# Transformer layer: gated LRU, mLSTM, ALiBi attention, cross-attention, final RMS norm

A Trainium2 kernel in Tile, and a series of changes to it. Each change is traced through the code, then its result is given.

The kernel streams 176 weight chunks from `ws` through `nc.sync` into the four-buffer `raw` tag; `split` turns each into a high and a low F32R part on ScalarE and VectorE, and `mm` adds three TensorE products per block into a PSUM accumulator of the `accp` pool. The input `xT` is staged in blocks and split the same way into `ah` and `al` tiles. Most work between the projections (LRU, mLSTM, attention, cross-attention, norms) is written as generators on `queue`, and `step()`, called after each `mm(i)` and twice while i < 8, advances the first one that is queued. `tc.manual_schedule()` is entered, so each engine and the `nc.sync` queue take their work in the order in which the code writes it, and Tile adds the semaphores and the slot waits. A tile therefore gets its slot only when the earlier holder's readers, which stand in those same queues, have finished.

## The inputs

The reference program's inputs, by name, type and shape:

~~~text
x: float32 [1, 256, 2048]
mem: float32 [1, 256, 2048]
mix_norm_g: float32 [1, 2048]
w_in: float32 [1, 2048, 6408]
lru_conv_w: float32 [1, 4, 512]
lru_conv_b: float32 [1, 512]
lru_wa: float32 [1, 4, 128, 128]
lru_ba: float32 [1, 512]
lru_wx: float32 [1, 4, 128, 128]
lru_bx: float32 [1, 512]
lru_lambda: float32 [1, 512]
ml_conv_w: float32 [1, 4, 768]
ml_conv_b: float32 [1, 768]
ml_wq: float32 [1, 192, 4, 4]
ml_wk: float32 [1, 192, 4, 4]
ml_wv: float32 [1, 192, 4, 4]
ml_bi: float32 [1, 4]
ml_bf: float32 [1, 4]
ml_norm_g: float32 [1, 768]
w_out: float32 [1, 2048, 2048]
xa_norm_g: float32 [1, 2048]
mem_norm_g: float32 [1, 2048]
xa_wq: float32 [1, 2048, 512]
xa_wkv: float32 [1, 2048, 1024]
xa_wo: float32 [1, 512, 2048]
final_norm_g: float32 [2048]
~~~

## The kernel

This version passes the check below.

~~~python
from collections import deque
from contextlib import ExitStack
import concourse.bass as bass
import concourse.tile as tile
from concourse import mybir
from concourse._compat import with_exitstack
from concourse.masks import make_identity
F32 = mybir.dt.float32
F32R = mybir.dt.float32r
AF = mybir.ActivationFunctionType
OP = mybir.AluOpType
AX = mybir.AxisListType
PSUM = bass.MemoryType.PSUM
T = 256
D = 2048
NK = D // 128
ML_DH = 192
RMS_EPS = 1e-6
LN_EPS = 1e-5
SLOPES = [0.25, 0.0625, 0.015625, 0.00390625, 0.5, 0.125]
DH_SCALE = 128 ** -0.5
ML_SCALE = ML_DH ** -0.5
O_LX, O_LZ, O_U, O_O, O_Z, O_IF, O_Q, O_K, O_V, O_MZ = (
    0, 512, 1024, 1792, 2560, 3328, 3336, 4104, 4872, 5640)
def _cols(*starts):
    return [(s, 128) for s in starts]
def _t(off, *tiles):
    return [off + 128 * i for i in tiles]
GROUPS = [
    ("lx", "w_in", "W", "x", _cols(*_t(O_LX, 0, 1, 2, 3))),
    ("u0", "w_in", "W", "x", _cols(*_t(O_U, 0, 1, 2, 3))),
    ("u1", "w_in", "W", "x", _cols(*_t(O_U, 4, 5), *_t(O_LZ, 0, 1))),
    ("o0", "w_in", "X", "x", [(O_O, 384), (O_IF, 8)]),
    ("o1", "w_in", "X", "x", [(O_O + 384, 384)]),
    ("q0", "w_in", "W", "x", _cols(*_t(O_LZ, 2, 3), *_t(O_Q, 0, 1))),
    ("q1", "w_in", "W", "x", _cols(*_t(O_Q, 2, 3, 4, 5))),
    ("k0", "w_in", "W", "x", _cols(*_t(O_K, 0, 1, 2, 3))),
    ("k1", "w_in", "W", "x", _cols(*_t(O_K, 4, 5), *_t(O_Z, 0, 1))),
    ("v0", "w_in", "X", "x", [(O_V, 384)]),
    ("v1", "w_in", "X", "x", [(O_V + 384, 384)]),
    ("z0", "w_in", "W", "x", _cols(*_t(O_Z, 2, 3, 4, 5))),
    ("z1", "w_in", "W", "x", _cols(*_t(O_MZ, 0, 1, 2, 3))),
    ("z2", "w_in", "W", "x", _cols(*_t(O_MZ, 4, 5))),
    ("out0", "w_out", "X", "y", [(0, 512)]),
    ("out1", "w_out", "X", "y", [(512, 512)]),
    ("out2", "w_out", "X", "y", [(1024, 512)]),
    ("out3", "w_out", "X", "y", [(1536, 512)]),
    ("ck", "xa_wkv", "W", "m", _cols(0, 128, 256, 384)),
    ("cq", "xa_wq", "X", "h", [(0, 512)]),
    ("cv", "xa_wkv", "X", "m", [(512, 512)]),
    ("wo0", "xa_wo", "X", "c", [(0, 512)]),
    ("wo1", "xa_wo", "X", "c", [(512, 512)]),
    ("wo2", "xa_wo", "X", "c", [(1024, 512)]),
    ("wo3", "xa_wo", "X", "c", [(1536, 512)]),
]
VEC = [("mix_g", 16), ("xa_g", 16), ("mem_g", 16), ("cw", 16), ("cb", 4), ("ba", 4), ("bx", 4),
       ("lam", 4), ("mcw", 24), ("mcb", 6), ("ng", 6), ("wq", 24), ("wk", 24), ("wv", 24), ("bif", 8)]
VO = {}
_n = 0
for _name, _w in VEC:
    VO[_name] = _n
    _n += _w
NV = _n
def _chunks():
    out, off = [], 0
    for g, (name, mat, kind, act, cols) in enumerate(GROUPS):
        n = sum(c for _, c in cols)
        nk = 4 if mat == "xa_wo" else NK
        for j in range(nk // 2):
            out.append((g, j, n, off))
            off += 2 * 128 * n
    return out, off
CHUNKS, WS_SIZE = _chunks()
@with_exitstack
def kernel_body(ctx: ExitStack, tc: tile.TileContext, xT, memT, x, mem, ws, vec_d, lw_d, fg_d, out):
    nc = tc.nc
    V, S, P, G = nc.vector, nc.scalar, nc.tensor, nc.gpsimd
    cst = ctx.enter_context(tc.tile_pool(name="cst", bufs=1))
    acts = ctx.enter_context(tc.tile_pool(name="acts", bufs=16))
    wraw = ctx.enter_context(tc.tile_pool(name="wraw", bufs=4))
    whl = ctx.enter_context(tc.tile_pool(name="whl", bufs=6))
    stage = ctx.enter_context(tc.tile_pool(name="stage", bufs=2))
    wk = ctx.enter_context(tc.tile_pool(name="wk", bufs=1))
    bdp = ctx.enter_context(tc.tile_pool(name="bdp", bufs=2))
    sm = ctx.enter_context(tc.tile_pool(name="sm", bufs=1))
    accp = ctx.enter_context(tc.tile_pool(name="accp", bufs=2, space=PSUM))
    psp = ctx.enter_context(tc.tile_pool(name="psp", bufs=4, space=PSUM))
    ctx.enter_context(tc.manual_schedule())
    RAW_BUFS, SPLIT_AHEAD = 4, 4
    nps = [0]
    def ps():
        nps[0] += 1
        return psp.tile([128, 512], F32, tag="ps", name=f"ps{nps[0]}")
    def big(tag, *shape):
        n = 1
        for s in shape:
            n *= s
        t = wk.tile([128, 1556], F32, tag=f"w{tag}", name=f"w{tag}")
        v = t[:, :n]
        if len(shape) == 2:
            v = v.rearrange("p (a b) -> p a b", a=shape[0])
        elif len(shape) == 3:
            v = v.rearrange("p (a b c) -> p a b c", a=shape[0], b=shape[1])
        return v
    def small(name, *shape):
        t = sm.tile([128, *shape], F32, name=name, tag=name)
        return t
    def tt(out, a, b, op):
        V.tensor_tensor(out, a, b, op)
    def stt(out, a, s, b, op0, op1):
        V.scalar_tensor_tensor(out, a, s, b, op0=op0, op1=op1)
    raw, hi_w, lo_w = {}, {}, {}
    vec = cst.tile([128, NV], F32, name="vec")
    def vc(name, i, n=1):
        return vec[:, VO[name] + i:VO[name] + i + n]
    def load(i):
        if i >= len(CHUNKS):
            return
        g, j, n, off = CHUNKS[i]
        r = wraw.tile([128, 1024], F32, tag="raw", name=f"raw{i}")
        raw[i] = r
        nc.sync.dma_start(r[:, :2 * n], bass.AP(tensor=ws.tensor, offset=ws.offset + off,
                                                ap=[[2 * n, 128], [1, 2 * n]]))
    def split(i):
        if i >= len(CHUNKS):
            return
        g, j, n, off = CHUNKS[i]
        r = raw.pop(i)
        h = whl.tile([128, 1024], F32R, tag="wh", name=f"wh{i}")
        l = whl.tile([128, 1024], F32R, tag="wl", name=f"wl{i}")
        if GROUPS[g][0] == "cq":
            for kk in range(2):
                sl = slice(kk * n, (kk + 1) * n)
                gk = vc("xa_g", 2 * j + kk)
                S.activation(h[:, sl], r[:, sl], AF.Copy, scale=gk)
                stt(l[:, sl], r[:, sl], gk, h[:, sl].bitcast(F32), OP.mult, OP.subtract)
        else:
            S.activation(h[:, :2 * n], r[:, :2 * n], AF.Copy)
            tt(l[:, :2 * n], r[:, :2 * n], h[:, :2 * n].bitcast(F32), OP.subtract)
        hi_w[i], lo_w[i] = h, l
    act_hi = {"x": [None] * 8, "y": [None] * 8, "m": [None] * 8, "h": [None] * 8, "c": [None] * 2}
    act_lo = {"x": [None] * 8, "y": [None] * 8, "m": [None] * 8, "h": [None] * 8, "c": [None] * 2}
    def act_pair(which, j):
        h = acts.tile([128, 512], F32R, tag="ah", name=f"ah_{which}{j}")
        l = acts.tile([128, 512], F32R, tag="al", name=f"al_{which}{j}")
        act_hi[which][j], act_lo[which][j] = h, l
        return h, l
    staged = {}
    def stage_load(which, src, j):
        if which == "x":
            if j % 3 == 0:
                staged["big"] = big(5 + j // 3, 3, 2, 256)
            t = staged["big"][:, j % 3]
        else:
            t = stage.tile([128, 2, 256], F32, tag="st", name=f"st_{which}{j}")
        staged[which, j] = t
        nc.sync.dma_start(t, src[:, 2 * j:2 * j + 2, :])
    def stage_split(which, gname, j):
        t = staged.pop((which, j))
        h, l = act_pair(which, j)
        for kk in range(2):
            sl = slice(kk * 256, kk * 256 + 256)
            gk = vc(gname, 2 * j + kk)
            S.activation(h[:, sl], t[:, kk, :], AF.Copy, scale=gk)
            stt(l[:, sl], t[:, kk, :], gk, h[:, sl].bitcast(F32), OP.mult, OP.subtract)
    def split_pair(which, j, src):
        h, l = act_pair(which, j)
        S.activation(h, src, AF.Copy)
        tt(l, src, h.bitcast(F32), OP.subtract)
    acc = {}
    def mm(i):
        g, j, n, off = CHUNKS[i]
        name, mat, kind, act, cols = GROUPS[g]
        h, l = hi_w.pop(i), lo_w.pop(i)
        if j == 0:
            acc[g] = accp.tile([128, 2, 512], F32, tag="acc", name=f"acc_{name}")
        a = acc[g]
        xh, xl = act_hi[act][j], act_lo[act][j]
        for kk in range(2):
            first = j == 0 and kk == 0
            last = j == 7 and kk == 1
            if kind == "W":
                mv_h, mv_l = xh[:, kk * 256:kk * 256 + 256], xl[:, kk * 256:kk * 256 + 256]
                for m in range(n // 128):
                    o = a[:, m // 2, (m % 2) * 256:(m % 2) * 256 + 256]
                    sl = slice(kk * n + m * 128, kk * n + m * 128 + 128)
                    P.matmul(o, h[:, sl], mv_h, start=first and m % 2 == 0, stop=False, skip_group_check=True)
                    P.matmul(o, h[:, sl], mv_l, start=False, stop=False, skip_group_check=True)
                    P.matmul(o, l[:, sl], mv_h, start=False, stop=last, skip_group_check=True)
            else:
                mh, ml = h[:, kk * n:kk * n + n], l[:, kk * n:kk * n + n]
                for t in range(2):
                    o = a[:, t, :n]
                    sl = slice(kk * 256 + t * 128, kk * 256 + t * 128 + 128)
                    P.matmul(o, xh[:, sl], mh, start=first, stop=False)
                    P.matmul(o, xh[:, sl], ml, start=False, stop=False)
                    P.matmul(o, xl[:, sl], mh, start=False, stop=last)
    for j in range(2):
        stage_load("x", xT, j)
        if j == 0:
            nc.sync.dma_start(vec, vec_d)
        load(j)
    stage_load("x", xT, 2)
    load(2)
    ident = cst.tile([128, 128], F32, name="ident")
    make_identity(nc, ident)
    ones = cst.tile([128, 256], F32, name="ones")
    V.memset(ones, 1.0)
    lw = big(9, 8, 128)
    def iota_dist(tile_ap, base):
        n = tile_ap.shape[-1]
        G.iota(tile_ap, pattern=[[-1, n]], base=base, channel_multiplier=1, allow_small_or_imprecise_dtypes=True)
        G.affine_select(tile_ap, tile_ap, pattern=[[-1, n]], compare_op=OP.is_ge, fill=1e32, base=base,
                        channel_multiplier=1)
    cmask = small("mask", 384)
    dmask = cst.tile([128, 32, 4], F32, name="dmask")
    bd = {}
    def expand(name):
        t = bdp.tile([128, 6, 128], F32, name=f"bd_{name}", tag="bd")
        bd[name] = t
        for c in range(6):
            G.tensor_tensor(t[:, c, :].rearrange("p (b o) -> p b o", o=4), dmask,
                            vc(name, 4 * c, 4)[:, None, :].to_broadcast([128, 32, 4]), OP.mult)
    def late_consts():
        G.memset(cmask, 0.0)
        for sl, n in ((slice(0, 256), 256), (slice(256, 384), 128)):
            G.affine_select(cmask[:, sl], cmask[:, sl], pattern=[[1, n]], compare_op=OP.is_ge, fill=-1e30, base=0,
                            channel_multiplier=-1)
        G.memset(dmask, 1.0)
        G.affine_select(dmask, dmask, pattern=[[-4, 32], [0, 4]], compare_op=OP.is_ge, fill=0.0, base=0,
                        channel_multiplier=1)
        G.affine_select(dmask, dmask, pattern=[[4, 32], [0, 4]], compare_op=OP.is_ge, fill=0.0, base=3,
                        channel_multiplier=-1)
        expand("wq")
        expand("wk")
    half = small("half", 8)
    V.memset(half, -0.5)
    def rstd_of(out_t, ssq, n, eps):
        V.tensor_scalar(out_t, ssq, 1.0 / n, eps, op0=OP.mult, op1=OP.add)
        w = out_t.shape[-1]
        G.tensor_tensor(out_t, out_t, half[:, :w], OP.pow)
    def log1p(out_t, e, name):
        n = e.shape[-1]
        s, q, s2 = small(name + "_s", n), small(name + "_q", n), small(name + "_s2", n)
        V.tensor_scalar(q, e, 2.0, None, op0=OP.add)
        V.reciprocal(q, q)
        tt(s, e, q, OP.mult)
        tt(s2, s, s, OP.mult)
        V.tensor_scalar(q, s2, 1.0 / 15.0, None, op0=OP.mult)
        for c in (13, 11, 9, 7, 5, 3):
            stt(q, q, 1.0 / c, s2, OP.add, OP.mult)
        stt(q, q, 1.0, s, OP.add, OP.mult)
        V.tensor_scalar(out_t, q, 2.0, None, op0=OP.mult)
    sp8, nsp8 = small("sp8", 4), small("nsp8", 4)
    def softplus_lam():
        lam = vc("lam", 0, 4)
        e, m = small("sp_e", 4), small("sp_m", 4)
        stt(e, lam, -1.0, lam, OP.mult, OP.max)
        S.activation(e, e, AF.Exp, scale=-1.0)
        log1p(sp8, e, "sp")
        V.tensor_scalar(m, lam, -1.0, 0.0, op0=OP.mult, op1=OP.max)
        tt(sp8, sp8, m, OP.add)
        V.tensor_scalar(sp8, sp8, 8.0, None, op0=OP.mult)
        V.tensor_scalar(nsp8, sp8, -1.0, None, op0=OP.mult)
    rstd = {}
    rrow = {}
    def stats(which, src, tags):
        ssq = small(f"ssq_{which}", 2, 2)
        tiles = []
        for t in range(2):
            for hf in range(2):
                p = big(tags[2 * t + hf], 1024)
                nc.sync.dma_start(p, src[t * 128:t * 128 + 128, hf * 1024:hf * 1024 + 1024])
                tiles.append((t, hf, p))
        if which == "m":
            yield
        for t, hf, p in tiles:
            S.activation(p, p, AF.Square, accum_out=ssq[:, t, hf:hf + 1])
            yield
        r = small(f"rstd_{which}", 2)
        rstd[which] = r
        tt(r, ssq[:, :, 0], ssq[:, :, 1], OP.add)
        rstd_of(r, r, D, RMS_EPS)
        yield
        d = small("yt", 512)[:, :256].rearrange("p (a b) -> p a b", a=2)
        for t in range(2):
            V.tensor_scalar(d[:, t, :], ident, r[:, t:t + 1], None, op0=OP.mult)
        yield
        p = ps()
        P.matmul(p[:, :256], ones[:, :128], d.rearrange("p a b -> p (a b)"), start=True, stop=True)
        rr = small("rrow", 256)
        rrow[which] = rr
        S.activation(rr, p[:, :256], AF.Copy)
    def rb(which):
        return rrow[which][:, None, :].to_broadcast([128, 2, 256])
    def bank(a, b):
        return a[:, b, :].rearrange("p (a b) -> p a b", a=2)
    L = {}
    def lru_evac(a):
        xp = big(1, 4, 259)
        L["xp"] = xp
        V.memset(xp[:, :, 0:3], 0.0)
        for b in range(2):
            tt(xp[:, 2 * b:2 * b + 2, 3:259], bank(a, b), rb("x"), OP.mult)
        yield
    def lru_core():
        xp = L["xp"]
        xc = big(2, 4, 256)
        for c in range(4):
            S.activation(xc[:, c, :], xp[:, c, 0:256], AF.Identity, scale=vc("cw", 4 * c), bias=vc("cb", c))
            for j in range(1, 4):
                stt(xc[:, c, :], xp[:, c, j:j + 256], vc("cw", 4 * c + j), xc[:, c, :], OP.mult, OP.add)
            yield
        r, ig = big(3, 4, 256), big(4, 4, 256)
        for c in range(4):
            p = ps()
            P.matmul(p[:, :256], lw[:, c, :], xc[:, c, :], start=True, stop=True)
            P.matmul(p[:, 256:], lw[:, 4 + c, :], xc[:, c, :], start=True, stop=True)
            S.activation(r[:, c, :], p[:, :256], AF.Sigmoid, bias=vc("ba", c))
            S.activation(ig[:, c, :], p[:, 256:], AF.Sigmoid, bias=vc("bx", c))
            yield
        aa, th = big(5, 4, 256), big(6, 4, 256)
        for c in range(4):
            S.activation(aa[:, c, :], r[:, c, :], AF.Exp, scale=nsp8[:, c:c + 1])
            S.activation(th[:, c, :], r[:, c, :], AF.Tanh, scale=sp8[:, c:c + 1])
            if c % 2:
                yield
        tt(r, aa, aa, OP.mult)
        yield
        stt(th, r, 1.0, th, OP.add, OP.mult)
        yield
        S.activation(th, th, AF.Sqrt)
        tt(ig, ig, xc, OP.mult)
        yield
        tt(ig, th, ig, OP.mult)
        yield
        for c in range(4):
            V.tensor_tensor_scan(r[:, c, :], aa[:, c, :], ig[:, c, :], 0.0, op0=OP.mult, op1=OP.add)
        L["h"] = r
        yield
    def silu_evac(dst, a, b):
        tt(dst, bank(a, b), rb("x"), OP.mult)
        S.activation(dst, dst, AF.Silu)
    def lru_z(a, b, c):
        if c == 0:
            L["sz"] = big(1, 4, 256)
        silu_evac(L["sz"][:, c:c + 2, :], a, b)
        yield
    def lru_y():
        for j in range(2):
            yt = small("yt", 512)
            tt(yt, L["h"][:, 2 * j:2 * j + 2, :].rearrange("p a b -> p (a b)"),
               L["sz"][:, 2 * j:2 * j + 2, :].rearrange("p a b -> p (a b)"), OP.mult)
            split_pair("y", j, yt)
            yield
    M = {}
    def u_evac(a, b, c):
        if c == 0:
            M["u"] = big(7, 6, 259)
            V.memset(M["u"][:, :, 0:3], 0.0)
        tt(M["u"][:, c:c + 2, 3:259], bank(a, b), rb("x"), OP.mult)
        yield
    def ml_conv():
        u, uc = M["u"], big(8, 6, 256)
        M["uc"] = uc
        for c in range(6):
            S.activation(uc[:, c, :], u[:, c, 0:256], AF.Identity, scale=vc("mcw", 4 * c), bias=vc("mcb", c))
            for j in range(1, 4):
                stt(uc[:, c, :], u[:, c, j:j + 256], vc("mcw", 4 * c + j), uc[:, c, :], OP.mult, OP.add)
            yield
        for c in range(0, 6, 2):
            S.activation(uc[:, c:c + 2, :], uc[:, c:c + 2, :], AF.Silu)
        yield
    def o_evac(a, part):
        if part == 0:
            M["o"] = big(9, 2, 768)
            M["if"] = small("if", 2, 8)
            for t in range(2):
                stt(M["if"][:, t, :], a[:, t, 384:392], rstd["x"][:, t:t + 1], vc("bif", 0, 8), OP.mult, OP.add)
        for t in range(2):
            S.activation(M["o"][:, t, part * 384:part * 384 + 384], a[:, t, :384], AF.Sigmoid,
                         scale=rstd["x"][:, t:t + 1])
        yield
    def ml_gates():
        iff = M["if"]
        lf, e = small("lf", 8), small("lf_e", 8)
        f = iff[:, :, 4:8]
        e3 = e.rearrange("p (a b) -> p a b", a=2)
        lf3 = lf.rearrange("p (a b) -> p a b", a=2)
        stt(e3, f, -1.0, f, OP.mult, OP.max)
        S.activation(e, e, AF.Exp, scale=-1.0)
        log1p(lf, e, "lf")
        stt(lf3, f, 0.0, lf3, OP.min, OP.subtract)
        w = big(6, 6, 256)[:4]
        sel = w[:, 4:6, :].rearrange("p a (b c) -> p (a b) c", b=2)
        M["sel"] = sel
        G.memset(sel, 1.0)
        for h in range(4):
            G.affine_select(sel[:, h, :], sel[:, h, :], pattern=[[0, 128]], compare_op=OP.is_equal, fill=0.0,
                            base=-h, channel_multiplier=1)
        yield
        p = ps()
        for t in range(2):
            P.transpose(p[:4, t * 128:t * 128 + 128], lf3[:, t, :], ident)
            P.transpose(p[:4, 256 + t * 128:256 + t * 128 + 128], iff[:, t, 0:4], ident)
        cb, av, cm, ncm = (w[:, i, :] for i in range(4))
        V.tensor_tensor_scan(cb, ones[:4, :], p[:4, 0:256], 0.0, op0=OP.mult, op1=OP.add)
        tt(av, p[:4, 256:512], cb, OP.subtract)
        V.tensor_tensor_scan(cm, ones[:4, :], av, 0.0, op0=OP.mult, op1=OP.max)
        V.tensor_scalar(ncm, cm, -1.0, None, op0=OP.mult)
        tt(cb, ncm, cb, OP.subtract)
        M["ncm"] = ncm
        yield
        p = ps()
        for t in range(2):
            P.transpose(p[:, t * 8:t * 8 + 4], av[:, t * 128:t * 128 + 128], ident[:4, :4])
            P.transpose(p[:, t * 8 + 4:t * 8 + 8], cb[:, t * 128:t * 128 + 128], ident[:4, :4])
        p3 = p[:, :16].rearrange("p (a b) -> p a b", a=2)
        acol, enb = small("acol", 2, 4), small("enb", 2, 4)
        V.tensor_copy(acol, p3[:, :, 0:4])
        S.activation(enb, p3[:, :, 4:8], AF.Exp)
        M["acol"], M["enb"] = acol, enb
        yield
    def ml_qkv():
        u, uc = M["u"], M["uc"]
        qT, kT, v = big(2, 6, 256), big(5, 6, 256), big(4, 2, 4, 193)
        M["q"], M["k"], M["v"] = qT, kT, v
        V.memset(v[:, :, :, 192:193], 1.0)
        for dst, w, sc in ((qT, "wq", 1.0), (kT, "wk", ML_SCALE)):
            for c in range(0, 6, 2):
                p = ps()
                for cc in range(2):
                    P.matmul(p[:, cc * 256:cc * 256 + 256], bd[w][:, c + cc, :], uc[:, c + cc, :], start=True, stop=True)
                S.activation(dst[:, c:c + 2, :], p.rearrange("p (a b) -> p a b", a=2), AF.Copy, scale=sc)
                yield
            if w == "wq":
                expand("wv")
        for t in range(2):
            for hp in range(2):
                p = ps()
                for c in range(3):
                    P.matmul(p[:, c * 128:c * 128 + 128], u[:, 3 * hp + c, 3 + t * 128:3 + t * 128 + 128],
                             bd["wv"][:, 3 * hp + c, :], start=True, stop=True)
                S.activation(v[:, t, 2 * hp:2 * hp + 2, 0:192], p[:, :384].rearrange("p (a b) -> p a b", a=2), AF.Copy)
            yield
    FULL = [0, 2, 3, 5]
    HALF = [(1, 0), (1, 64), (4, 0), (4, 64)]
    def ml_heads():
        qT, kT, v = M["q"], M["k"], M["v"]
        acol, ncm = M["acol"], M["ncm"]
        hh = big(3, 2, 768)
        M["h"] = hh
        E, Sp, PT, ND = {}, {}, {}, {}
        def scores(h):
            pn = ps()
            P.matmul(pn[:, :256], M["sel"][:, h, :], ncm, start=True, stop=True)
            e = small(f"mo_l{h % 2}", 384)
            E[h] = e
            stt(e[:, :256], pn[:, :256], acol[:, 0, h:h + 1], cmask[:, :256], OP.add, OP.add)
            stt(e[:, 256:], pn[:, 128:256], acol[:, 1, h:h + 1], cmask[:, 256:], OP.add, OP.add)
            S.activation(e, e, AF.Exp)
            p = ps()
            f, (hf, b) = FULL[h], HALF[h]
            for sl, s0, j0 in ((slice(0, 256), 0, 0), (slice(256, 384), 128, 128)):
                P.matmul(p[:, sl], kT[:, f, s0:s0 + 128], qT[:, f, j0:256], start=True, stop=False)
                P.matmul(p[:, sl], kT[b:b + 64, hf, s0:s0 + 128], qT[b:b + 64, hf, j0:256], start=False, stop=True)
            tt(e, p[:, :384], e, OP.mult)
        def values(h):
            e = E[h]
            for t in range(2):
                if h % 2 == 0:
                    ND[t] = ps()
                o = ND[t][:, (h % 2) * 193:(h % 2) * 193 + 193]
                P.matmul(o, e[:, t * 128:t * 128 + 128], v[:, 0, h, :], start=True, stop=t == 0)
                if t:
                    P.matmul(o, e[:, 256:384], v[:, 1, h, :], start=False, stop=True)
        def outputs(hp):
            for t in range(2):
                nd = ND[t][:, :386].rearrange("p (a b) -> p a b", a=2)
                rd = small("ml_rd", 2)
                tt(rd, nd[:, :, 192], M["enb"][:, t, 2 * hp:2 * hp + 2], OP.max)
                stt(rd, nd[:, :, 192], -1.0, rd, OP.mult, OP.max)
                V.reciprocal(rd, rd)
                for hh_ in range(2):
                    h = 2 * hp + hh_
                    sl = slice(h * 192, h * 192 + 192)
                    stt(hh[:, t, sl], nd[:, hh_, 0:192], rd[:, hh_:hh_ + 1], M["o"][:, t, sl], OP.mult, OP.mult)
        for n in range(6):
            if n < 4:
                scores(n)
            yield
            if 1 <= n <= 4:
                values(n - 1)
            yield
            if n in (2, 4):
                outputs(n // 2 - 1)
            yield
    def ml_norm():
        hh = M["h"]
        mv, rs = small("ml_mv", 8, 2), small("ml_rs", 8)
        for t in range(2):
            for h in range(4):
                st = small("ml_st", 6)
                V.bn_stats(st, hh[:, t, h * 192:h * 192 + 192])
                V.bn_aggr(mv[:, 4 * t + h, :], st)
            yield
        V.tensor_scalar(rs, mv[:, :, 1], LN_EPS, None, op0=OP.add)
        G.tensor_tensor(rs, rs, half[:, :8], OP.pow)
        yield
        for t in range(2):
            for h in range(4):
                sl = slice(h * 192, h * 192 + 192)
                i = 4 * t + h
                V.tensor_scalar(hh[:, t, sl], hh[:, t, sl], mv[:, i, 0:1], rs[:, i:i + 1], op0=OP.subtract, op1=OP.mult)
            yield
        hT = big(5, 6, 256)
        M["hT"] = hT
        for c in range(0, 6, 2):
            p = ps()
            for cc in range(2):
                for t in range(2):
                    P.transpose(p[:, cc * 256 + t * 128:cc * 256 + t * 128 + 128],
                                hh[:, t, (c + cc) * 128:(c + cc) * 128 + 128], ident)
            for cc in range(2):
                S.activation(hT[:, c + cc, :], p[:, cc * 256:cc * 256 + 256], AF.Copy, scale=vc("ng", c + cc))
            yield
    def ml_z(a, b, c):
        if c == 0:
            M["sz"] = big(6, 6, 256)
        silu_evac(M["sz"][:, c:c + 2, :], a, b)
        yield
    def gated_y(src, sz, base):
        for j in range(3):
            yt = small("yt", 512)
            tt(yt, src[:, 2 * j:2 * j + 2, :].rearrange("p a b -> p (a b)"),
               sz[:, 2 * j:2 * j + 2, :].rearrange("p a b -> p (a b)"), OP.mult)
            split_pair("y", base + j, yt)
            yield
    B = {}
    def qk_evac(which, tag, a, b, c):
        if c == 0:
            B[which] = big(tag, 6, 256)
        tt(B[which][:, c:c + 2, :], bank(a, b), rb("x"), OP.mult)
        yield
    def v_evac(a, part):
        if part == 0:
            B["v"] = big(9, 2, 768)
        for t in range(2):
            S.activation(B["v"][:, t, part * 384:part * 384 + 384], a[:, t, :384], AF.Copy, scale=rstd["x"][:, t:t + 1])
        yield
    def mo_heads():
        q, k, v = B["q"], B["k"], B["v"]
        dist = small("mask", 384)
        iota_dist(dist[:, :128], 0)
        iota_dist(dist[:, 128:], 128)
        oT = big(1, 6, 256)
        B["o"] = oT
        Lg, PT = {}, {}
        def scores(h):
            p = ps()
            P.matmul(p[:, 0:128], q[:, h, 0:128], k[:, h, 0:128], start=True, stop=True)
            P.matmul(p[:, 128:384], q[:, h, 128:256], k[:, h, :], start=True, stop=True)
            l = small(f"mo_l{h % 2}", 384)
            Lg[h] = l
            stt(l, dist, -SLOPES[h] / DH_SCALE, p[:, :384], OP.mult, OP.add)
            mx, sm_ = small(f"mo_mx{h % 3}", 2), small(f"mo_sm{h % 3}", 2)
            V.reduce_max(mx[:, 0:1], l[:, 0:128], axis=AX.X)
            V.reduce_max(mx[:, 1:2], l[:, 128:384], axis=AX.X)
            V.tensor_scalar(mx, mx, -DH_SCALE, None, op0=OP.mult)
            for t, sl in ((0, slice(0, 128)), (1, slice(128, 384))):
                S.activation(l[:, sl], l[:, sl], AF.Exp, scale=DH_SCALE, bias=mx[:, t:t + 1], accum_out=sm_[:, t:t + 1])
            V.reciprocal(sm_, sm_)
            for t, sl in ((0, slice(0, 128)), (1, slice(128, 384))):
                V.tensor_scalar(l[:, sl], l[:, sl], sm_[:, t:t + 1], None, op0=OP.mult)
        def transposes(h):
            l = Lg[h]
            p = ps()
            for i in range(3):
                P.transpose(p[:, i * 128:i * 128 + 128], l[:, i * 128:i * 128 + 128], ident)
            pt = small(f"mo_p{h % 2}", 384)
            PT[h] = pt
            S.activation(pt, p[:, :384], AF.Copy)
        def values(h):
            pt = PT[h]
            p = ps()
            vs = slice(h * 128, h * 128 + 128)
            P.matmul(p[:, 0:256], v[:, 0, vs], pt[:, 0:256], start=True, stop=False, skip_group_check=True)
            P.matmul(p[:, 128:256], v[:, 1, vs], pt[:, 256:384], start=False, stop=True, skip_group_check=True)
            V.tensor_copy(oT[:, h, :], p[:, 0:256])
        for n in range(8):
            if n < 6:
                scores(n)
            if n >= 2:
                values(n - 2)
            if 1 <= n <= 6:
                transposes(n - 1)
            yield
    def mo_z(a, b, c):
        if c == 0:
            B["sz"] = big(2, 6, 256)
        silu_evac(B["sz"][:, c:c + 2, :], a, b)
        yield
    def mo_y(j0, j1):
        for j in range(j0, j1):
            yt = small("yt", 512)
            tt(yt, B["o"][:, 2 * j:2 * j + 2, :].rearrange("p a b -> p (a b)"),
               B["sz"][:, 2 * j:2 * j + 2, :].rearrange("p a b -> p (a b)"), OP.mult)
            split_pair("y", 5 + j, yt)
            yield
    X1 = {}
    XT_TAGS = (3, 4, 7, 8)
    ssq1 = small("ssq1", 2, 4)
    def x1_load(g):
        X1[g] = big(XT_TAGS[g], 2, 512)
        nc.sync.dma_start(X1[g], bass.AP(tensor=x.tensor, offset=x.offset + g * 512,
                                         ap=[[D, 128], [128 * D, 2], [1, 512]]))
        return
        yield
    def x1_evac(a, g):
        t1 = X1[g]
        for t in range(2):
            tt(t1[:, t, :], a[:, t, :], t1[:, t, :], OP.add)
            junk = small("yt", 512)
            S.activation(junk, t1[:, t, :], AF.Square, accum_out=ssq1[:, t, g:g + 1])
        yield
        for j in range(2):
            p = ps()
            for kk in range(2):
                for t in range(2):
                    P.transpose(p[:, kk * 256 + t * 128:kk * 256 + t * 128 + 128],
                                t1[:, t, (2 * j + kk) * 128:(2 * j + kk) * 128 + 128], ident)
            split_pair("h", 2 * g + j, p)
            yield
    def x1_rstd():
        r = small("rstd_1", 2)
        rstd["1"] = r
        V.reduce_sum(r, ssq1, axis=AX.X)
        rstd_of(r, r, D, RMS_EPS)
        yield
    def mem_prep():
        for j in range(8):
            stage_load("m", memT, j)
            yield
            if j >= 1:
                stage_split("m", "mem_g", j - 1)
                yield
        stage_split("m", "mem_g", 7)
        yield
    C = {}
    def ck_evac(a):
        C["k"] = big(1, 4, 256)
        for b in range(2):
            tt(C["k"][:, 2 * b:2 * b + 2, :], bank(a, b), rb("m"), OP.mult)
        yield
    def cq_evac(a):
        q = big(2, 2, 512)
        for t in range(2):
            S.activation(q[:, t, :], a[:, t, :], AF.Copy, scale=rstd["1"][:, t:t + 1])
        yield
        qT = big(5, 2, 512)
        for t in range(2):
            p = ps()
            for h in range(4):
                P.transpose(p[:, h * 128:h * 128 + 128], q[:, t, h * 128:h * 128 + 128], ident)
            S.activation(qT[:, t, :], p, AF.Copy)
        yield
        pr = [big(6, 4, 256), big(9, 4, 256)]
        for t in range(2):
            mx, sm_ = small(f"ca_mx{t}", 4), small(f"ca_sm{t}", 4)
            for hp in range(2):
                p = ps()
                for hh_ in range(2):
                    h = 2 * hp + hh_
                    P.matmul(p[:, hh_ * 256:hh_ * 256 + 256], qT[:, t, h * 128:h * 128 + 128], C["k"][:, h, :],
                             start=True, stop=True)
                V.reduce_max(mx[:, 2 * hp:2 * hp + 2], p.rearrange("p (a b) -> p a b", a=2), axis=AX.X)
                V.tensor_scalar(mx[:, 2 * hp:2 * hp + 2], mx[:, 2 * hp:2 * hp + 2], -DH_SCALE, None, op0=OP.mult)
                for hh_ in range(2):
                    h = 2 * hp + hh_
                    S.activation(pr[t][:, h, :], p[:, hh_ * 256:hh_ * 256 + 256], AF.Exp, scale=DH_SCALE,
                                 bias=mx[:, h:h + 1], accum_out=sm_[:, h:h + 1])
            V.reciprocal(sm_, sm_)
            for h in range(4):
                V.tensor_scalar(pr[t][:, h, :], pr[t][:, h, :], sm_[:, h:h + 1], None, op0=OP.mult)
            yield
        C["pT"] = [big(2, 4, 2, 128), big(5, 4, 2, 128)]
        for t in range(2):
            for hp in range(2):
                p = ps()
                for i in range(4):
                    h, m = 2 * hp + i // 2, i % 2
                    P.transpose(p[:, i * 128:i * 128 + 128], pr[t][:, h, m * 128:m * 128 + 128], ident)
                S.activation(C["pT"][t][:, 2 * hp:2 * hp + 2, :, :].rearrange("p a b c -> p (a b c)"), p, AF.Copy)
            yield
    def cv_out(a):
        v = big(6, 2, 512)
        for t in range(2):
            S.activation(v[:, t, :], a[:, t, :], AF.Copy, scale=rstd["m"][:, t:t + 1])
        C["oh"], C["ol"] = [], []
        for t in range(2):
            p = ps()
            for h in range(4):
                for m in range(2):
                    P.matmul(p[:, h * 128:h * 128 + 128], v[:, m, h * 128:h * 128 + 128], C["pT"][t][:, h, m, :],
                             start=m == 0, stop=m == 1)
            oh, ol = act_pair("c", t)
            S.activation(oh, p, AF.Copy)
            tt(ol, p, oh.bitcast(F32), OP.subtract)
            C["oh"].append(oh)
            C["ol"].append(ol)
    ssq2 = small("ssq2", 2, 4)
    fgt = []
    def fg_load(tags):
        for i, tag in enumerate(tags):
            t = big(tag, 1024)
            fgt.append(t)
            nc.sync.dma_start(t, bass.AP(tensor=fg_d.tensor, offset=fg_d.offset + i * 1024, ap=[[0, 128], [1, 1024]]))
    def wo_unit(first, g, t):
        p = ps()
        for h in range(4):
            i = first + 2 * g + h // 2
            hw, lw_ = hi_w[i], lo_w[i]
            sl, n = slice(h * 128, h * 128 + 128), (h % 2) * 512
            P.matmul(p, C["oh"][t][:, sl], hw[:, n:n + 512], start=h == 0, stop=False)
            P.matmul(p, C["oh"][t][:, sl], lw_[:, n:n + 512], start=False, stop=False)
            P.matmul(p, C["ol"][t][:, sl], hw[:, n:n + 512], start=False, stop=h == 3)
        x1 = X1[g][:, t, :]
        tt(x1, p, x1, OP.add)
        junk = small("yt", 512)
        S.activation(junk, x1, AF.Square, accum_out=ssq2[:, t, g:g + 1])
    def final(t):
        r = small(f"rstd_2{t}", 1)
        V.reduce_sum(r, ssq2[:, t, :], axis=AX.X)
        rstd_of(r, r, D, RMS_EPS)
        for g in range(4):
            x1 = X1[g][:, t, :]
            gb = fgt[g // 2][:, (g % 2) * 512:(g % 2) * 512 + 512]
            if g % 2 == 0:
                S.activation(x1, x1, AF.Copy, scale=r)
                G.tensor_tensor(x1, x1, gb, OP.mult)
            else:
                stt(x1, x1, r, gb, OP.mult, OP.mult)
            nc.sync.dma_start(out[t * 128:t * 128 + 128, g * 512:g * 512 + 512], x1)
    queue = deque()
    def bg(*gens):
        queue.extend(gens)
    def urgent(*gens):
        for g in reversed(gens):
            queue.appendleft(g)
    def step():
        while queue:
            try:
                next(queue[0])
                return
            except StopIteration:
                queue.popleft()
    def drain():
        while queue:
            step()
    def call(f, *args):
        f(*args)
        yield
    def done(name, a):
        if name == "lx":
            urgent(lru_evac(a))
            bg(call(softplus_lam), lru_core())
        elif name == "u0":
            urgent(u_evac(a, 0, 0), u_evac(a, 1, 2))
        elif name == "u1":
            urgent(u_evac(a, 0, 4), lru_z(a, 1, 0))
            bg(ml_conv(), ml_qkv())
        elif name == "o0":
            urgent(o_evac(a, 0))
            bg(ml_gates())
        elif name == "o1":
            urgent(o_evac(a, 1))
        elif name == "q0":
            urgent(lru_z(a, 0, 2), qk_evac("q", 7, a, 1, 0))
            bg(lru_y(), ml_heads())
        elif name == "q1":
            urgent(qk_evac("q", 7, a, 0, 2), qk_evac("q", 7, a, 1, 4))
        elif name == "k0":
            urgent(qk_evac("k", 8, a, 0, 0), qk_evac("k", 8, a, 1, 2))
            bg(ml_norm())
        elif name == "k1":
            urgent(qk_evac("k", 8, a, 0, 4), ml_z(a, 1, 0))
        elif name == "v0":
            urgent(v_evac(a, 0))
        elif name == "v1":
            urgent(v_evac(a, 1))
            bg(mo_heads())
        elif name == "z0":
            urgent(ml_z(a, 0, 2), ml_z(a, 1, 4))
            bg(gated_y(M["hT"], M["sz"], 2))
        elif name == "z1":
            urgent(mo_z(a, 0, 0), mo_z(a, 1, 2))
            bg(mo_y(0, 2))
        elif name == "z2":
            urgent(mo_z(a, 0, 4))
            bg(mo_y(2, 3), x1_load(0), x1_load(1), stats("m", mem, (5, 6, 9, 1)), x1_load(2), x1_load(3), mem_prep())
        elif name.startswith("out"):
            g = int(name[3])
            urgent(x1_evac(a, g))
            if g == 3:
                bg(x1_rstd())
        elif name == "ck":
            urgent(ck_evac(a))
        elif name == "cq":
            urgent(cq_evac(a))
        elif name == "cv":
            C["acc"] = a
    first_wo = next(i for i, c in enumerate(CHUNKS) if GROUPS[c[0]][0] == "wo0")
    NS = first_wo
    bg(stats("x", x, (1, 2, 3, 4)))
    for j in range(2):
        stage_split("x", "mix_g", j)
        split(j)
    for j in range(3, 8):
        stage_load("x", xT, j)
        if j < 6:
            load(j)
    nc.sync.dma_start(lw, lw_d)
    late_consts()
    nl, nsx = 6, 2
    nsp = 2
    for i in range(NS):
        while nsx < 8 and nsx <= i + 2:
            stage_split("x", "mix_g", nsx)
            nsx += 1
        while nsp <= min(i + SPLIT_AHEAD, 2 * i + 2):
            split(nsp)
            nsp += 1
            while nl < nsp + RAW_BUFS:
                load(nl)
                nl += 1
        mm(i)
        g, j = CHUNKS[i][:2]
        if (j == 7):
            done(GROUPS[g][0], acc.pop(g))
        step()
        if i < 8:
            step()
    drain()
    cv_out(C["acc"])
    fg_load((1, 9))
    while nsp < first_wo + 6:
        split(nsp)
        nsp += 1
        load(nl)
        nl += 1
    wo_unit(first_wo, 0, 0)
    wo_unit(first_wo, 0, 1)
    while nsp < len(CHUNKS):
        split(nsp)
        nsp += 1
    for g in range(1, 4):
        wo_unit(first_wo, g, 0)
    final(0)
    for g in range(1, 4):
        wo_unit(first_wo, g, 1)
    final(1)
def kernel(**inputs):
    import numpy as np
    import concourse.bacc as bacc
    from concourse.bass_utils import run_bass_kernel_spmd
    a = {k: np.asarray(v) for k, v in inputs.items()}
    x, mem = a["x"][0], a["mem"][0]
    def tok_t(m):
        return np.ascontiguousarray(m.T.reshape(NK, 128, T).transpose(1, 0, 2))
    mats = {k: a[k][0] for k in ("w_in", "w_out", "xa_wq", "xa_wkv", "xa_wo")}
    parts = []
    for name, mat, kind, act, cols in GROUPS:
        w = np.concatenate([mats[mat][:, s:s + c] for s, c in cols], axis=1)
        n = w.shape[1]
        w = w.reshape(-1, 2, 128, n).transpose(0, 2, 1, 3)
        parts.append(w.reshape(-1))
    ws = np.concatenate(parts)
    def col(v):
        return v.reshape(-1, 128).T
    def taps(w):
        return w.T.reshape(-1, 128, 4).transpose(1, 0, 2).reshape(128, -1)
    def blocks(w):
        return w.reshape(6, 128, 4).transpose(1, 0, 2).reshape(128, 24)
    vec = np.concatenate([
        col(a["mix_norm_g"][0]), col(a["xa_norm_g"][0]), col(a["mem_norm_g"][0]),
        taps(a["lru_conv_w"][0]), col(a["lru_conv_b"][0]), col(a["lru_ba"][0]), col(a["lru_bx"][0]),
        col(a["lru_lambda"][0]), taps(a["ml_conv_w"][0]), col(a["ml_conv_b"][0]), col(a["ml_norm_g"][0]),
        blocks(a["ml_wq"][0]), blocks(a["ml_wk"][0]), blocks(a["ml_wv"][0]),
        np.tile(np.concatenate([a["ml_bi"][0], a["ml_bf"][0]])[None, :], (128, 1))], axis=1)
    lw = np.concatenate([a["lru_wa"][0], a["lru_wx"][0]], axis=0).transpose(1, 0, 2)
    arrays = {"xT": tok_t(x), "memT": tok_t(mem), "x": x, "mem": mem, "ws": ws, "vec": vec, "lw": lw,
              "fg": a["final_norm_g"]}
    arrays = {k: np.ascontiguousarray(v) for k, v in arrays.items()}
    nc = bacc.Bacc("TRN2", target_bir_lowering=False, num_devices=1)
    aps = [nc.dram_tensor(k, v.shape, F32, kind="ExternalInput").ap() for k, v in arrays.items()]
    out = nc.dram_tensor("out", (T, D), F32, kind="ExternalOutput").ap()
    with tile.TileContext(nc) as tc:
        kernel_body(tc, *aps, out)
    r = run_bass_kernel_spmd(nc, [arrays], core_ids=[0])
    return r.results[0]["out"].reshape(1, T, D)
~~~

## The check

Each version is built for the chip and then run in the instruction-level simulator with its race detector on. The run must end, and the outputs must be finite and agree with the reference within bounds. A version can fail by a data race (a PSUM bank conflict among them), a semaphore race, a deadlock, NaN or inf, wrong values, a read of memory that it has not written, or a refusal by the build. The simulator fills memory that was never written with NaN and refuses most reads of bytes that still belong to an earlier tile. Tile gives a tile its slot at its first write; tiles of one tag take their slots in the order in which the code first writes them, while other ready work may be reordered; a deadlock over slots is found when the kernel is built.

## Change 1, to the kernel above

~~~diff
--- before.py
+++ after.py
@@ -86,7 +86,7 @@
     accp = ctx.enter_context(tc.tile_pool(name="accp", bufs=2, space=PSUM))
     psp = ctx.enter_context(tc.tile_pool(name="psp", bufs=4, space=PSUM))
     ctx.enter_context(tc.manual_schedule())
-    RAW_BUFS, SPLIT_AHEAD = 4, 4
+    RAW_AHEAD, SPLIT_AHEAD = 7, 4
     nps = [0]
     def ps():
         nps[0] += 1
@@ -255,7 +255,7 @@
     def softplus_lam():
         lam = vc("lam", 0, 4)
         e, m = small("sp_e", 4), small("sp_m", 4)
-        stt(e, lam, -1.0, lam, OP.mult, OP.max)
+        V.tensor_scalar(e, lam, 0.0, None, op0=OP.abs_max)
         S.activation(e, e, AF.Exp, scale=-1.0)
         log1p(sp8, e, "sp")
         V.tensor_scalar(m, lam, -1.0, 0.0, op0=OP.mult, op1=OP.max)
@@ -387,7 +387,7 @@
         f = iff[:, :, 4:8]
         e3 = e.rearrange("p (a b) -> p a b", a=2)
         lf3 = lf.rearrange("p (a b) -> p a b", a=2)
-        stt(e3, f, -1.0, f, OP.mult, OP.max)
+        V.tensor_scalar(e3, f, 0.0, None, op0=OP.abs_max)
         S.activation(e, e, AF.Exp, scale=-1.0)
         log1p(lf, e, "lf")
         stt(lf3, f, 0.0, lf3, OP.min, OP.subtract)
@@ -478,8 +478,7 @@
             for t in range(2):
                 nd = ND[t][:, :386].rearrange("p (a b) -> p a b", a=2)
                 rd = small("ml_rd", 2)
-                tt(rd, nd[:, :, 192], M["enb"][:, t, 2 * hp:2 * hp + 2], OP.max)
-                stt(rd, nd[:, :, 192], -1.0, rd, OP.mult, OP.max)
+                stt(rd, nd[:, :, 192], 0.0, M["enb"][:, t, 2 * hp:2 * hp + 2], OP.abs_max, OP.max)
                 V.reciprocal(rd, rd)
                 for hh_ in range(2):
                     h = 2 * hp + hh_
@@ -817,22 +816,21 @@
         split(j)
     for j in range(3, 8):
         stage_load("x", xT, j)
-        if j < 6:
-            load(j)
+        load(j)
     nc.sync.dma_start(lw, lw_d)
     late_consts()
-    nl, nsx = 6, 2
+    nl, nsx = 8, 2
     nsp = 2
     for i in range(NS):
+        while nl <= i + RAW_AHEAD:
+            load(nl)
+            nl += 1
         while nsx < 8 and nsx <= i + 2:
             stage_split("x", "mix_g", nsx)
             nsx += 1
         while nsp <= min(i + SPLIT_AHEAD, 2 * i + 2):
             split(nsp)
             nsp += 1
-            while nl < nsp + RAW_BUFS:
-                load(nl)
-                nl += 1
         mm(i)
         g, j = CHUNKS[i][:2]
         if (j == 7):
@@ -841,13 +839,14 @@
         if i < 8:
             step()
     drain()
+    while nl < len(CHUNKS):
+        load(nl)
+        nl += 1
     cv_out(C["acc"])
     fg_load((1, 9))
     while nsp < first_wo + 6:
         split(nsp)
         nsp += 1
-        load(nl)
-        nl += 1
     wo_unit(first_wo, 0, 0)
     wo_unit(first_wo, 0, 1)
     while nsp < len(CHUNKS):
~~~

The change issues weight loads by a fixed distance, RAW_AHEAD = 7, ahead of mm(i), with loads 6 and 7 moved before the main loop, and computes three absolute values with abs_max. Two things are to be checked: whether every raw slot a load waits for is released by a split that needs no DMA queued later on nc.sync, and whether outputs still yields max(|nd|, enb) in rd.

Before the main loop, loads 0 to 7 are written against `bufs=4`. Loads 0 to 3 fill the slots, loads 4 and 5 follow `split(0)` and `split(1)`, and `load(6)` takes raw 2's slot from `split(2)` at i = 0. `load(7)` needs `split(3)`, which is written at i = 1, since `min(i + SPLIT_AHEAD, 2 * i + 2)` is 2 at i = 0.

Ahead of `split(3)` stand the two `step()` calls of i = 0. They put the four stats("x") loads on `nc.sync` behind `load(7)`, and two `Square` activations on ScalarE. The Trainium skill's page "PSUM — Partial Sum Buffer" calls that engine's queue strict FIFO. So `load(7)` waits for `split(3)`, `split(3)` waits behind `Square`, and `Square` waits for a load behind `load(7)`. Raw 3 to 6 hold all four slots and none can come free.

In `outputs`, as arithmetic `OP.abs_max` against 0.0 gives |nd| and `OP.max` takes `enb`, the value of the two deleted instructions. That arithmetic holds; the slot circle does not open.

Verdict: it deadlocks.

Result: the version deadlocked.

~~~text
DeadlockException: Deadlock detected!
Tile raw7_150 (needed by I-151, InstDMACopy from kernel.py::122) is waiting for a slot of tag 'raw' of pool 'wraw' (bufs=4); all of that tag's slots are held by raw3_137, raw4_140, raw5_143, raw6_147.
If the tiles on a line above must be live at the same time, raise bufs= for their tag or give some of them another tag.
  line 896, in kernel: with tile.TileContext(nc) as tc:
~~~

## Change 2, to the kernel above

~~~diff
--- before.py
+++ after.py
@@ -76,7 +76,7 @@
     nc = tc.nc
     V, S, P, G = nc.vector, nc.scalar, nc.tensor, nc.gpsimd
     cst = ctx.enter_context(tc.tile_pool(name="cst", bufs=1))
-    acts = ctx.enter_context(tc.tile_pool(name="acts", bufs=16))
+    acts = ctx.enter_context(tc.tile_pool(name="acts", bufs=8))
     wraw = ctx.enter_context(tc.tile_pool(name="wraw", bufs=4))
     whl = ctx.enter_context(tc.tile_pool(name="whl", bufs=6))
     stage = ctx.enter_context(tc.tile_pool(name="stage", bufs=2))
@@ -119,6 +119,11 @@
         g, j, n, off = CHUNKS[i]
         r = wraw.tile([128, 1024], F32, tag="raw", name=f"raw{i}")
         raw[i] = r
+        if i < 2:
+            for kk in range(2):
+                nc.sync.dma_start(r[:, kk * n:kk * n + n], bass.AP(tensor=ws.tensor, offset=ws.offset + off + kk * n,
+                                                                  ap=[[2 * n, 128], [1, n]]))
+            return
         nc.sync.dma_start(r[:, :2 * n], bass.AP(tensor=ws.tensor, offset=ws.offset + off,
                                                 ap=[[2 * n, 128], [1, 2 * n]]))
     def split(i):
~~~

The change halves the acts pool from 16 to 8 buffers per tag and loads each of the first two weight chunks with two DMAs, one per half. Two things are to be checked: whether the two strided DMAs fill r[:, :2 * n] with the same layout as the single one, and whether each y pair gets its ah and al slots without waiting on an mm that depends on later work.

For chunks 0 and 1, n is 512. The DMA for half kk starts at `off + kk * n`, steps `2 * n` per partition, moves n elements and writes `r[:, kk * n:kk * n + n]`. Element c of row p comes from `off + p * 2n + c` in both forms, so the two halves fill all 1024 columns with the same layout.

The eight x pairs take all 8 `ah` slots. The groups `lx` to `z2` all read act "x", so x block 0 has its last reader in `mm(104)`, the first chunk of `z2`. `lru_y` is queued after `mm(47)` and is first stepped after `mm(49)`, behind `lru_z`, `qk_evac` and the end of `ml_gates`. There `split_pair("y", 0, yt)` writes `ah` on ScalarE.

By then splits reach chunk 53. `split(54)` is written at i = 50, behind the y write in ScalarE's strict FIFO. The y write waits for `mm(104)`, `mm(104)` needs `split(104)`, and `split(104)` stands behind the y write. With 8 of 8 slots held, the circle is closed.

Verdict: it deadlocks.

Result: the version deadlocked.

~~~text
DeadlockException: Deadlock detected!
Tile ah_y0_1799 (needed by I-1801, InstActivation from kernel.py::173) is waiting for a slot of tag 'ah' of pool 'acts' (bufs=8); all of that tag's slots are held by ah_x0_117, ah_x1_127, ah_x2_175, ah_x3_223, ah_x4_267, ah_x5_316, ah_x6_356, ah_x7_392.
Tile raw58_1807 (needed by I-1808, InstDMACopy from kernel.py::127) is waiting for a slot of tag 'raw' of pool 'wraw' (bufs=4); all of that tag's slots are held by raw54_1667, raw55_1706, raw56_1738, raw57_1771.
If the tiles on a line above must be live at the same time, raise bufs= for their tag or give some of them another tag.
  line 902, in kernel: with tile.TileContext(nc) as tc:
~~~

## Change 3, to the kernel above

~~~diff
--- before.py
+++ after.py
@@ -86,7 +86,7 @@
     accp = ctx.enter_context(tc.tile_pool(name="accp", bufs=2, space=PSUM))
     psp = ctx.enter_context(tc.tile_pool(name="psp", bufs=4, space=PSUM))
     ctx.enter_context(tc.manual_schedule())
-    RAW_BUFS, SPLIT_AHEAD = 4, 4
+    RAW_AHEAD, SPLIT_AHEAD = 7, 4
     nps = [0]
     def ps():
         nps[0] += 1
@@ -255,7 +255,7 @@
     def softplus_lam():
         lam = vc("lam", 0, 4)
         e, m = small("sp_e", 4), small("sp_m", 4)
-        stt(e, lam, -1.0, lam, OP.mult, OP.max)
+        V.tensor_scalar(e, lam, 0.0, None, op0=OP.abs_max)
         S.activation(e, e, AF.Exp, scale=-1.0)
         log1p(sp8, e, "sp")
         V.tensor_scalar(m, lam, -1.0, 0.0, op0=OP.mult, op1=OP.max)
@@ -817,22 +817,21 @@
         split(j)
     for j in range(3, 8):
         stage_load("x", xT, j)
-        if j < 6:
-            load(j)
+        load(j)
     nc.sync.dma_start(lw, lw_d)
     late_consts()
-    nl, nsx = 6, 2
+    nl, nsx = 8, 2
     nsp = 2
     for i in range(NS):
+        while nl <= i + RAW_AHEAD:
+            load(nl)
+            nl += 1
         while nsx < 8 and nsx <= i + 2:
             stage_split("x", "mix_g", nsx)
             nsx += 1
         while nsp <= min(i + SPLIT_AHEAD, 2 * i + 2):
             split(nsp)
             nsp += 1
-            while nl < nsp + RAW_BUFS:
-                load(nl)
-                nl += 1
         mm(i)
         g, j = CHUNKS[i][:2]
         if (j == 7):
@@ -841,13 +840,14 @@
         if i < 8:
             step()
     drain()
+    while nl < len(CHUNKS):
+        load(nl)
+        nl += 1
     cv_out(C["acc"])
     fg_load((1, 9))
     while nsp < first_wo + 6:
         split(nsp)
         nsp += 1
-        load(nl)
-        nl += 1
     wo_unit(first_wo, 0, 0)
     wo_unit(first_wo, 0, 1)
     while nsp < len(CHUNKS):
~~~

The change paces weight loads by RAW_AHEAD = 7 relative to mm(i), issues loads 6 and 7 before the main loop, and uses abs_max in softplus_lam. Two things are to be checked: whether abs_max against 0.0 gives |lam| in e, and whether the split that frees the raw slot for load(7) can run without the stats("x") loads that follow it on nc.sync.

In `softplus_lam`, the deleted line computes max(-lam, lam). The new one applies `OP.abs_max` with 0.0 to `lam`, which as arithmetic is also |lam|, and `e` then goes through `AF.Exp` with scale -1.0 as before. As arithmetic the value in `e` is the same.

The prologue now writes loads 3 to 7, between the loads of x blocks 3 to 7, after `split(0)` and `split(1)`. The `raw` tag has four slots: loads 0 to 3 fill them, loads 4 and 5 reuse those of raw 0 and 1, and `load(6)` reuses raw 2's after `split(2)` at i = 0. `load(7)` must wait for `split(3)`, written at i = 1.

At i = 0, after `mm(0)`, two `step()` calls run stats("x"). Its four loads join `nc.sync` behind `load(7)`, and its first two `Square` activations join ScalarE ahead of `split(3)`. ScalarE works in order, so `split(3)` waits for `Square`, `Square` for a stats load, that load for `load(7)`, and `load(7)` for `split(3)`. Four slots are held by raw 3 to 6, and zero can be released.

Verdict: it deadlocks.

Result: the version deadlocked.

~~~text
DeadlockException: Deadlock detected!
Tile raw7_150 (needed by I-151, InstDMACopy from kernel.py::122) is waiting for a slot of tag 'raw' of pool 'wraw' (bufs=4); all of that tag's slots are held by raw3_137, raw4_140, raw5_143, raw6_147.
If the tiles on a line above must be live at the same time, raise bufs= for their tag or give some of them another tag.
  line 897, in kernel: with tile.TileContext(nc) as tc:
~~~

## Change 4, to the kernel above

~~~diff
--- before.py
+++ after.py
@@ -147,12 +147,7 @@
         return h, l
     staged = {}
     def stage_load(which, src, j):
-        if which == "x":
-            if j % 3 == 0:
-                staged["big"] = big(5 + j // 3, 3, 2, 256)
-            t = staged["big"][:, j % 3]
-        else:
-            t = stage.tile([128, 2, 256], F32, tag="st", name=f"st_{which}{j}")
+        t = stage.tile([128, 2, 256], F32, tag="st", name=f"st_{which}{j}")
         staged[which, j] = t
         nc.sync.dma_start(t, src[:, 2 * j:2 * j + 2, :])
     def stage_split(which, gname, j):
~~~

The change stages the x blocks in the two-buffer st tag of the stage pool instead of in slices of big tiles 5 to 7. Two things are to be checked: whether stage_load of block 2, written before stage_split of block 0, can obtain its st slot, and whether the stage_splits that free slots for blocks 4 to 7 can run without the stats("x") loads queued behind them on nc.sync.

On `nc.sync`, blocks 0 and 1 and `vec` come before block 2, and the `st` tag has two slots. `stage_split` of block 0 is the first activation on ScalarE and needs only block 0 and `vec`, both queued ahead. It frees a slot, so block 2 is loaded although its load is written earlier than that split.

Block 3 takes the slot of block 1, and block 4 takes that of block 2, whose `stage_split` is written at i = 0 before `mm(0)`. Block 5 needs `stage_split` of block 3. The test `nsx <= i + 2` puts it at i = 1, behind the two `step()` calls of i = 0, which write the four stats("x") loads and two `Square` activations.

The Trainium skill's page "DMA: Bandwidth & Descriptors" says that a DMA's wait is served on the issuing sequencer before dispatch, so block 5's wait holds back the stats loads. `Square` then has no data, ScalarE cannot pass it to reach block 3's split, and both slots stay with blocks 3 and 4. Block 5 waits for ever.

Verdict: it deadlocks.

Result: the version deadlocked.

~~~text
DeadlockException: Deadlock detected!
Tile st_x5_145 (needed by I-146, InstDMACopy from kernel.py::152) is waiting for a slot of tag 'st' of pool 'stage' (bufs=2); all of that tag's slots are held by st_x3_137, st_x4_141.
If the tiles on a line above must be live at the same time, raise bufs= for their tag or give some of them another tag.
  line 892, in kernel: with tile.TileContext(nc) as tc:
~~~

## Change 5, to the kernel above

~~~diff
--- before.py
+++ after.py
@@ -86,7 +86,7 @@
     accp = ctx.enter_context(tc.tile_pool(name="accp", bufs=2, space=PSUM))
     psp = ctx.enter_context(tc.tile_pool(name="psp", bufs=4, space=PSUM))
     ctx.enter_context(tc.manual_schedule())
-    RAW_BUFS, SPLIT_AHEAD = 4, 4
+    RAW_AHEAD, SPLIT_AHEAD = 7, 4
     nps = [0]
     def ps():
         nps[0] += 1
@@ -147,12 +147,7 @@
         return h, l
     staged = {}
     def stage_load(which, src, j):
-        if which == "x":
-            if j % 3 == 0:
-                staged["big"] = big(5 + j // 3, 3, 2, 256)
-            t = staged["big"][:, j % 3]
-        else:
-            t = stage.tile([128, 2, 256], F32, tag="st", name=f"st_{which}{j}")
+        t = stage.tile([128, 2, 256], F32, tag="st", name=f"st_{which}{j}")
         staged[which, j] = t
         nc.sync.dma_start(t, src[:, 2 * j:2 * j + 2, :])
     def stage_split(which, gname, j):
@@ -255,7 +250,7 @@
     def softplus_lam():
         lam = vc("lam", 0, 4)
         e, m = small("sp_e", 4), small("sp_m", 4)
-        stt(e, lam, -1.0, lam, OP.mult, OP.max)
+        V.tensor_scalar(e, lam, 0.0, None, op0=OP.abs_max)
         S.activation(e, e, AF.Exp, scale=-1.0)
         log1p(sp8, e, "sp")
         V.tensor_scalar(m, lam, -1.0, 0.0, op0=OP.mult, op1=OP.max)
@@ -272,8 +267,7 @@
                 p = big(tags[2 * t + hf], 1024)
                 nc.sync.dma_start(p, src[t * 128:t * 128 + 128, hf * 1024:hf * 1024 + 1024])
                 tiles.append((t, hf, p))
-        if which == "m":
-            yield
+        yield
         for t, hf, p in tiles:
             S.activation(p, p, AF.Square, accum_out=ssq[:, t, hf:hf + 1])
             yield
@@ -387,7 +381,7 @@
         f = iff[:, :, 4:8]
         e3 = e.rearrange("p (a b) -> p a b", a=2)
         lf3 = lf.rearrange("p (a b) -> p a b", a=2)
-        stt(e3, f, -1.0, f, OP.mult, OP.max)
+        V.tensor_scalar(e3, f, 0.0, None, op0=OP.abs_max)
         S.activation(e, e, AF.Exp, scale=-1.0)
         log1p(lf, e, "lf")
         stt(lf3, f, 0.0, lf3, OP.min, OP.subtract)
@@ -478,8 +472,7 @@
             for t in range(2):
                 nd = ND[t][:, :386].rearrange("p (a b) -> p a b", a=2)
                 rd = small("ml_rd", 2)
-                tt(rd, nd[:, :, 192], M["enb"][:, t, 2 * hp:2 * hp + 2], OP.max)
-                stt(rd, nd[:, :, 192], -1.0, rd, OP.mult, OP.max)
+                stt(rd, nd[:, :, 192], 0.0, M["enb"][:, t, 2 * hp:2 * hp + 2], OP.abs_max, OP.max)
                 V.reciprocal(rd, rd)
                 for hh_ in range(2):
                     h = 2 * hp + hh_
@@ -817,22 +810,21 @@
         split(j)
     for j in range(3, 8):
         stage_load("x", xT, j)
-        if j < 6:
-            load(j)
+        load(j)
     nc.sync.dma_start(lw, lw_d)
     late_consts()
-    nl, nsx = 6, 2
+    nl, nsx = 8, 2
     nsp = 2
     for i in range(NS):
+        while nl <= i + RAW_AHEAD:
+            load(nl)
+            nl += 1
         while nsx < 8 and nsx <= i + 2:
             stage_split("x", "mix_g", nsx)
             nsx += 1
         while nsp <= min(i + SPLIT_AHEAD, 2 * i + 2):
             split(nsp)
             nsp += 1
-            while nl < nsp + RAW_BUFS:
-                load(nl)
-                nl += 1
         mm(i)
         g, j = CHUNKS[i][:2]
         if (j == 7):
@@ -841,13 +833,14 @@
         if i < 8:
             step()
     drain()
+    while nl < len(CHUNKS):
+        load(nl)
+        nl += 1
     cv_out(C["acc"])
     fg_load((1, 9))
     while nsp < first_wo + 6:
         split(nsp)
         nsp += 1
-        load(nl)
-        nl += 1
     wo_unit(first_wo, 0, 0)
     wo_unit(first_wo, 0, 1)
     while nsp < len(CHUNKS):
~~~

The change stages x blocks in the two-buffer st tag, paces weight loads by RAW_AHEAD = 7, makes stats always yield after its loads, and uses abs_max for absolute values. Two things are to be checked: whether every st or raw slot awaited on nc.sync is freed by work that needs no later DMA of that queue, and whether stats("x") writes rrow["x"] before lru_evac reads it.

The prologue queues on `nc.sync`: block 3, `load(3)`, block 4, `load(4)`, block 5, and so on to `load(7)`, then `lw`. The `st` tag has two slots. Block 3 reuses block 1's and block 4 reuses block 2's after its `stage_split` at i = 0. Block 5 needs `stage_split` of block 3, written at i = 1.

At i = 0 two `step()` calls run. The first issues the four stats("x") loads, behind block 5, and stops at the new `yield`; the second writes one `Square` on ScalarE, ahead of block 3's split. Block 5 waits for that split, the split is behind `Square` in an in-order queue, and `Square` waits for loads behind block 5. Blocks 3 and 4 keep both slots. `load(7)` holds a second circle, needing `split(3)` past the same `Square`, but it stands behind block 5 and is never reached.

As written, stats("x") sets `rrow["x"]` on its eighth step, at i = 3, and `lru_evac` follows `mm(7)`, so that order holds. The queue still cannot move past block 5.

Verdict: it deadlocks.

Result: the version deadlocked.

~~~text
DeadlockException: Deadlock detected!
Tile st_x5_145 (needed by I-146, InstDMACopy from kernel.py::152) is waiting for a slot of tag 'st' of pool 'stage' (bufs=2); all of that tag's slots are held by st_x3_137, st_x4_141.
If the tiles on a line above must be live at the same time, raise bufs= for their tag or give some of them another tag.
  line 890, in kernel: with tile.TileContext(nc) as tc:
~~~

## Change 6, to the kernel above

~~~diff
--- before.py
+++ after.py
@@ -272,8 +272,7 @@
                 p = big(tags[2 * t + hf], 1024)
                 nc.sync.dma_start(p, src[t * 128:t * 128 + 128, hf * 1024:hf * 1024 + 1024])
                 tiles.append((t, hf, p))
-        if which == "m":
-            yield
+        yield
         for t, hf, p in tiles:
             S.activation(p, p, AF.Square, accum_out=ssq[:, t, hf:hf + 1])
             yield
~~~

The change makes stats yield after issuing its four loads for "x" as well as for "m", so the first Square activation moves to the following step. Two things are to be checked: whether stats("x") has set rstd["x"] and rrow["x"] before done("lx") puts lru_evac at the front of queue, and whether the tiles of tags 1 to 4 are fully read before big hands those tags out again.

For "x", stats now takes eight calls: the loads, four `Square` steps, the step that computes `r`, the step that builds `d`, and the tail that writes `rr`. While i < 8 there are two `step()` calls per chunk, so these fall at i = 0 to 3. `rstd["x"]` is set by the fifth call's successor at i = 2, and `rrow["x"]` by the eighth call at i = 3. `done("lx")` runs only after `mm(7)`, so `lru_evac` finds both, and Tile orders its read of the row after the write.

The tiles of tags 1 to 4 are read by one `Square` each, the last of which is written at i = 2. `lru_evac` next takes tag 1 at i = 7, and `lru_core` takes tags 2, 3 and 4 from i = 8. Each tag has one slot, and the first write of the new tile waits for the `Square` of its tag.

The `Square` itself needs only stats loads. On `nc.sync` they follow `load(6)`, whose slot comes from `split(2)`, written on ScalarE before any `Square`. `load(7)` is queued behind the stats loads, so no wait turns back on itself.

Verdict: it passes the check.

Result: the version passed the check.

## Change 7, to the kernel above

~~~diff
--- before.py
+++ after.py
@@ -86,7 +86,7 @@
     accp = ctx.enter_context(tc.tile_pool(name="accp", bufs=2, space=PSUM))
     psp = ctx.enter_context(tc.tile_pool(name="psp", bufs=4, space=PSUM))
     ctx.enter_context(tc.manual_schedule())
-    RAW_BUFS, SPLIT_AHEAD = 4, 4
+    RAW_AHEAD, SPLIT_AHEAD = 7, 4
     nps = [0]
     def ps():
         nps[0] += 1
@@ -147,12 +147,7 @@
         return h, l
     staged = {}
     def stage_load(which, src, j):
-        if which == "x":
-            if j % 3 == 0:
-                staged["big"] = big(5 + j // 3, 3, 2, 256)
-            t = staged["big"][:, j % 3]
-        else:
-            t = stage.tile([128, 2, 256], F32, tag="st", name=f"st_{which}{j}")
+        t = stage.tile([128, 2, 256], F32, tag="st", name=f"st_{which}{j}")
         staged[which, j] = t
         nc.sync.dma_start(t, src[:, 2 * j:2 * j + 2, :])
     def stage_split(which, gname, j):
@@ -255,7 +250,7 @@
     def softplus_lam():
         lam = vc("lam", 0, 4)
         e, m = small("sp_e", 4), small("sp_m", 4)
-        stt(e, lam, -1.0, lam, OP.mult, OP.max)
+        V.tensor_scalar(e, lam, 0.0, None, op0=OP.abs_max)
         S.activation(e, e, AF.Exp, scale=-1.0)
         log1p(sp8, e, "sp")
         V.tensor_scalar(m, lam, -1.0, 0.0, op0=OP.mult, op1=OP.max)
@@ -387,7 +382,7 @@
         f = iff[:, :, 4:8]
         e3 = e.rearrange("p (a b) -> p a b", a=2)
         lf3 = lf.rearrange("p (a b) -> p a b", a=2)
-        stt(e3, f, -1.0, f, OP.mult, OP.max)
+        V.tensor_scalar(e3, f, 0.0, None, op0=OP.abs_max)
         S.activation(e, e, AF.Exp, scale=-1.0)
         log1p(lf, e, "lf")
         stt(lf3, f, 0.0, lf3, OP.min, OP.subtract)
@@ -478,8 +473,7 @@
             for t in range(2):
                 nd = ND[t][:, :386].rearrange("p (a b) -> p a b", a=2)
                 rd = small("ml_rd", 2)
-                tt(rd, nd[:, :, 192], M["enb"][:, t, 2 * hp:2 * hp + 2], OP.max)
-                stt(rd, nd[:, :, 192], -1.0, rd, OP.mult, OP.max)
+                stt(rd, nd[:, :, 192], 0.0, M["enb"][:, t, 2 * hp:2 * hp + 2], OP.abs_max, OP.max)
                 V.reciprocal(rd, rd)
                 for hh_ in range(2):
                     h = 2 * hp + hh_
@@ -817,22 +811,21 @@
         split(j)
     for j in range(3, 8):
         stage_load("x", xT, j)
-        if j < 6:
-            load(j)
+        load(j)
     nc.sync.dma_start(lw, lw_d)
     late_consts()
-    nl, nsx = 6, 2
+    nl, nsx = 8, 2
     nsp = 2
     for i in range(NS):
+        while nl <= i + RAW_AHEAD:
+            load(nl)
+            nl += 1
         while nsx < 8 and nsx <= i + 2:
             stage_split("x", "mix_g", nsx)
             nsx += 1
         while nsp <= min(i + SPLIT_AHEAD, 2 * i + 2):
             split(nsp)
             nsp += 1
-            while nl < nsp + RAW_BUFS:
-                load(nl)
-                nl += 1
         mm(i)
         g, j = CHUNKS[i][:2]
         if (j == 7):
@@ -841,13 +834,14 @@
         if i < 8:
             step()
     drain()
+    while nl < len(CHUNKS):
+        load(nl)
+        nl += 1
     cv_out(C["acc"])
     fg_load((1, 9))
     while nsp < first_wo + 6:
         split(nsp)
         nsp += 1
-        load(nl)
-        nl += 1
     wo_unit(first_wo, 0, 0)
     wo_unit(first_wo, 0, 1)
     while nsp < len(CHUNKS):
~~~

The change stages x blocks in the two-buffer st tag, paces weight loads by RAW_AHEAD = 7 relative to mm(i), and computes three absolute values with abs_max. Two things are to be checked: whether the fused stt in outputs gives max(|nd|, enb) in rd, and whether the stage_split and split calls that free st and raw slots can run without the stats("x") loads queued later on nc.sync.

In `outputs`, the new `stt` takes `nd[:, :, 192]`, applies `OP.abs_max` with 0.0 and then `OP.max` with `enb`. As arithmetic that is max(|nd|, enb), which the two deleted instructions built as max(nd, enb) followed by the maximum with -nd. As arithmetic `rd` keeps its value.

The x blocks share two `st` slots. Blocks 3 and 4 take those of blocks 1 and 2, the latter freed by `stage_split` of block 2 at i = 0. Block 5 needs `stage_split` of block 3, and `nsx <= i + 2` places that at i = 1. Before it, the two `step()` calls of i = 0 write the four stats("x") loads on `nc.sync`, behind block 5, and two `Square` activations on ScalarE.

ScalarE is in order: block 3's split waits behind `Square`, `Square` waits for a stats load, the load waits behind block 5, and block 5 waits for that split. Both slots stay held. `load(7)` has a like circle, needing `split(3)` of i = 1 for raw 3's slot, but block 5 precedes it on `nc.sync` and blocks first.

Verdict: it deadlocks.

Result: the version deadlocked.

~~~text
DeadlockException: Deadlock detected!
Tile st_x5_145 (needed by I-146, InstDMACopy from kernel.py::152) is waiting for a slot of tag 'st' of pool 'stage' (bufs=2); all of that tag's slots are held by st_x3_137, st_x4_141.
If the tiles on a line above must be live at the same time, raise bufs= for their tag or give some of them another tag.
  line 891, in kernel: with tile.TileContext(nc) as tc:
~~~
